# A change to a kernel

A Trainium2 kernel in Tile. Each change is traced through the code before it is run; then its result is given, and at the end why.

## The inputs

From the reference program:

~~~python
D_MODEL = 1024
BATCH = 1
SEQ = 256
DEPTH = 1
HEAD_DIM = 64
GRID_W = 64
NA_HEADS = 8
NA_KH_MAX = 8
NA_KW = 16
NA_QCB = NA_KW
NA_SPAN = 2 * NA_KW
SW_HEADS = 8
SW_KV_HEADS = 2
SW_WINDOW = 128
SW_BLOCK = 128
T5_BUCKETS = 32
T5_MAX_DIST = 128
FFN_HIDDEN = -(-8 * D_MODEL // (3 * 256)) * 256
A_W = NA_HEADS * HEAD_DIM
B_QW = SW_HEADS * HEAD_DIM
B_KVW = SW_KV_HEADS * HEAD_DIM
IN_WIDTHS = [A_W, A_W, A_W, B_QW, B_KVW, B_KVW, D_MODEL, D_MODEL]
IN_WIDTH = sum(IN_WIDTHS)
IN_SPLITS = list(np.cumsum(IN_WIDTHS)[:-1])
RMS_EPS = 1e-6
NEG_INF = -1e30
CHUNK = 64
MIX_WIDTH = D_MODEL
RET_WIDTH = MIX_WIDTH // 2
RWKV_WIDTH = MIX_WIDTH - RET_WIDTH
RET_HEADS = 4
RET_HEAD_DIM = RET_WIDTH // RET_HEADS
RWKV_HEAD_DIM = 64
RWKV_HEADS = RWKV_WIDTH // RWKV_HEAD_DIM
DECAY_LORA = 64
AAA_LORA = 64
GATE_LORA = 128
RWKV_COLS = 3 * RWKV_WIDTH + DECAY_LORA + AAA_LORA + GATE_LORA
IN_COLS = 4 * RET_WIDTH + RWKV_COLS
N_GROUPS = 4
EXPERTS_PER_GROUP = 8
TOP_K = 2
def setup_inputs(seed=0):
    out = dict(first_inputs(seed))
    for name, value in second_inputs(seed + 1).items():
        if name != "x":
            out[name + "_2"] = value
    return out
def setup_inputs(seed=0):
    import zlib
    import numpy as np
    out = dict(_drawn_inputs(seed))
    spreads = {}
    factors = {'q_norm_a': 3.502,
     'k_norm_a': 3.23,
     'q_norm_b': 4.144,
     'k_norm_b': 4.974,
     'sink_b': 6.514,
     't5_table': 3.097,
     'ret_gn_gain_2': 3.738,
     'rwkv_k_k_2': 3.939,
     'rwkv_gn_gain_2': 7.001,
     'norm2_gain_2': 2.877,
     'b_route_group_2': 8.0,
     'b_route_expert_2': 3.577,
     'final_norm_gain_2': 2.852}
    for name, (base, spread) in spreads.items():
        noise = np.random.default_rng([zlib.crc32(name.encode()), seed]).standard_normal(out[name].shape)
        drawn = base * np.exp(spread * noise) if base else spread * noise
        out[name] = __import__('jax').numpy.asarray(drawn.astype(out[name].dtype))
    for name, factor in factors.items():
        out[name] = (out[name] * factor).astype(out[name].dtype)
    return out
~~~

## The kernel

This version passes the check below. Parts that the changes do not touch are left out, as marked.

~~~python
import math
from contextlib import ExitStack
import numpy as np
import concourse.bass as bass
import concourse.tile as tile
from concourse import mybir
from concourse._compat import with_exitstack
from concourse.masks import make_identity
F32 = mybir.dt.float32
F32R = mybir.dt.float32r
I32 = mybir.dt.int32
AF = mybir.ActivationFunctionType
ALU = mybir.AluOpType
AX = mybir.AxisListType
PSUM = bass.MemoryType.PSUM
DRAM = bass.MemoryType.DRAM
D, T, TT, KC = 1024, 256, 2, 8
H = 8
FF = 2816
# ... lines 20 to 26 stand in the diff
    def tok(name, nk, c0, n, size):
        m = size // n
        plan.extend((name, k, min(m, nk - k), c0, n) for k in range(0, nk, m))
    def feat(name, nk, c0, n, size):
        w = size // nk
        plan.extend((name, 0, nk, c, w) for c in range(c0, c0 + n, w))
    for c0 in (0, 512, 1024, 1536):
        tok("w_in", 8, c0, 512, U1)
    tok("w_in", 8, 2048, 256, U1)
    feat("w_in", 8, 2304, 2048, U1)
    for c0 in (0, 512):
        for b in "ab":
            feat("w_branch_" + b, 4, c0, 512, U1)
    for c0 in (0, 512):
        tok("w_out", 8, c0, 512, U1)
    for c0 in range(0, FF, 256):
        for w in ("w_gate", "w_up"):
            feat(w, 8, c0, 256, U1)
    for c0 in (0, 512):
        tok("w_down", 22, c0, 512, U1)
    for c0, n in ((3584, 256), (2560, 512), (3072, 512), (2048, 512)):
        feat("w_in_2", 8, c0, n, 1024)
    for c0 in range(0, 2048, 512):
        tok("w_in_2", 8, c0, 512, 1024)
    plan.extend(("w_out_2", k, 2, c0, 512) for k4 in (0, 4) for c0 in (0, 512) for k in (k4, k4 + 2))
    return plan
def constants():
    c = {}
    col = np.arange(64)
    start = np.clip(col - 8, 0, 48)[:, None]
    ok = (col[None, :] >= start) & (col[None, :] < start + 16)
    c["na_mask"] = np.tile(np.where(ok, 0.0, NEG).astype(np.float32), (2, 1))
    rel = np.arange(-255, 257)
    n = np.abs(rel)
    large = 8 + (np.log(np.maximum(n, 1) / 8) / np.log(128 / 8) * 8).astype(np.int32)
    bucket = (rel > 0) * 16 + np.where(n < 8, n, np.minimum(large, 15))
    c["t5_hot"] = (np.arange(128)[:, None] == bucket[None, :]).astype(np.float32)
    c["t5_mask"] = np.where(n <= 128, 0.0, NEG).astype(np.float32)
    half = np.arange(64, dtype=np.float32)
    inv = np.float32(10000.0) ** (-half / np.float32(64))
    ang = np.arange(T, dtype=np.float32)[:, None] * inv[None, :]
    cos, sin = np.cos(ang), np.sin(ang)
    rope = np.stack([np.concatenate([cos, cos], 1), np.concatenate([-sin, sin], 1)], 1)
    c["rope"] = np.ascontiguousarray(rope.reshape(TT, 128, 2, 128).transpose(1, 0, 2, 3).astype(np.float32))
    i = np.arange(T)
    key, qry = i[:, None], i[None, :]
    w = []
    for h in range(4):
        lg = math.log(1.0 - 2.0 ** (-5.0 - h))
        same, past = key // 64 == qry // 64, key // 64 < qry // 64
        w.append(np.where(same | past, np.exp(lg * np.abs(qry - key)), 0.0))
    w = np.stack(w)
    w = np.concatenate([w[:, :128], w[:, 128:, 128:]], 2).transpose(1, 0, 2)
    c["ret_w"] = np.ascontiguousarray(w.astype(np.float32))
    s, t = np.arange(128)[:, None], np.arange(128)[None, :]
    same = s // 64 == t // 64
    upto, before = same & (s <= t), same & (s < t)
    cols = [upto * -math.exp(-0.5), before * -math.exp(-0.5),
            np.tile(before[:64, :64], (2, 1)), np.tile(upto[:64, :64], (2, 1))]
    for b in (16, 32):
        cols.append((s // (2 * b) == t // (2 * b)) & (s % (2 * b) < b) & (t % (2 * b) >= b))
    p = np.arange(128)
    for ch in range(4):
        cols.append(np.arange(H)[None, :] == 2 * ch + p[:, None] // 64)
    for ch in range(4):
        cols.append(p[:, None] == 2 * ch + p[None, :] // 64)
    for sgn in (1.0, -1.0):
        for hf in range(2):
            cols.append((p[:, None] // 64 == hf) * sgn)
    cols.append(np.tile(np.eye(16).reshape(1, 256), (128, 1)))
    cols.append(p[:, None] // 16 == np.arange(8)[None, :])
    c["mix"] = np.ascontiguousarray(np.concatenate(cols, 1).astype(np.float32))
    e = np.zeros((128, 204), np.float32)
    e[:, 0:4] = 4 - np.arange(4)
    e[:, 4:36] = 32 - np.arange(32)
    e[:, 36:68] = np.arange(32) - 4096
    e[:, 68:196] = (p[:, None] < p[None, :]) - 4096 * np.eye(128)
    e[:, 196:200] = p[:, None] // 32 == np.arange(4)
    e[:, 200:204] = NEG
    c["moe"] = e
    return c
@with_exitstack
def model(ctx: ExitStack, tc: tile.TileContext, a: dict, out: bass.AP):
    nc = tc.nc
    V, S, G, PE, SP = nc.vector, nc.scalar, nc.gpsimd, nc.tensor, nc.sync
    def pool(name, bufs=1, st=ctx, **k):
# ... lines 113 to 132 left out
    G.memset(mhalf, -0.5)
    ones = cp.tile([128, 128], F32, name="ones")
    nc.gpsimd.memset(ones, 1.0)
    def row_bcast(ap, n, name, p=cp):
        t = p.tile([128, n], F32, name=name)
        SP.dma_start(t, bass.AP(tensor=ap.tensor, offset=ap.offset, ap=[[0, 128], [1, n]]))
        return t
    def rsqrt(ss, n, scale, eps, name, op=ALU.add):
        v = sm.tile([128, n], F32, name=name + "v", bufs=2)
        V.tensor_scalar(v, ss, scale, eps, op0=ALU.mult, op1=op)
# ... lines 143 to 146 left out
        V.tensor_scalar(z.bitcast(I32), v.bitcast(I32), 1, None, op0=ALU.logical_shift_right)
# ... lines 148 to 157 left out
    class Weights:
# ... lines 159 to 163 left out
        def load(self, *key):
            if key not in self.loaded:
                n = key[2] * key[4]
                r = self.loaded[key] = self.raw.tile([128, self.size], F32, name="raw")[:, :n]
                SP.dma_start(r, bass.AP(tensor=a["dense"].tensor, offset=a["dense"].offset + where[key], ap=[[n, 128], [1, n]]))
# ... lines 169 to 179 left out
        def token_major(self, name, nk, c0, n, xh, xl):
            o = [acc(), acc()]
            step = self.size // n
            for k0 in range(0, nk, step):
                m = min(step, nk - k0)
                h, l = self.block(name, k0, m, c0, n)
                for t in range(TT):
                    ts = slice(t * 128, t * 128 + 128)
                    for k in range(m):
                        for i, (x_, w_) in enumerate(((xh, h), (xh, l), (xl, h))):
# ... lines 190 to 192 left out
        def feature_major(self, name, nk, c0, n, xh, xl):
            step = self.size // nk
            for c in range(c0, c0 + n, step):
                h, l = self.block(name, 0, nk, c, step)
                for j in range(step // 128):
# ... lines 198 to 201 left out
                    js = slice(j * 128, j * 128 + 128)
                    for k in range(nk):
                        for i, (x_, w_) in enumerate(((xh, h), (xl, h), (xh, l))):
# ... lines 205 to 207 left out
    def split(src, hi, lo, first=S, second=V):
        if first is S:
            S.activation(hi, src, AF.Copy)
# ... lines 211 to 214 left out
    desc4, desc32, slot = ce[:, 0:4], ce[:, 4:36], ce[:, 36:68]
# ... lines 216 to 218 left out
    def router_operands():
        SP.dma_start(ce, a["moe"])
        SP.dma_start(wr, a["w_route"].rearrange("(k p) e -> p k e", p=128))
        SP.dma_start(br, bass.AP(tensor=a["b_route"].tensor, offset=a["b_route"].offset, ap=[[0, 128], [1, 36]]))
    class Normed:
# ... lines 224 to 230 left out
        def part(self, t, g):
            ts, ks = slice(t * 128, t * 128 + 128), slice(4 * g, 4 * g + 4)
# ... lines 233 to 236 left out
            V.tensor_tensor(z, p.rearrange("p (k q) -> p k q", k=4), self.gain[:, ks, None].to_broadcast([128, 4, 128]),
# ... lines 238 to 241 left out
            S.activation(j, x[:, t, g * 512:(g + 1) * 512], AF.Square, scale=D ** -0.5, accum_out=self.ss[:, t, g:g + 1])
        def factors(self, rows=True):
            v = sm.tile([128, TT], F32, name="nrv", bufs=2)
            V.scalar_tensor_tensor(v, self.ss[:, :, 0], 1e-6, self.ss[:, :, 1], op0=ALU.add, op1=ALU.add)
            if not rows:
                self.rs = sm.tile([128, TT], F32, name="nry", bufs=2)
                G.tensor_tensor(self.rs, v, mhalf.to_broadcast([128, TT]), op=ALU.pow)
                return
            self.rs = newton(v, TT, "nr")
# ... lines 251 to 253 left out
            for t in range(TT):
                V.tensor_scalar(d[:, t], ident, self.rs[:, t:t + 1], None, op0=ALU.mult)
                PE.matmul(p[:, t * 128:(t + 1) * 128], ones, d[:, t], start=True, stop=True)
            S.activation(self.rb, p[:, :T], AF.Copy)
        def times_rows(self, z, o):
            V.tensor_tensor(z, o, self.rb[:, None, :].to_broadcast([128, 2, T]), op=ALU.mult)
# ... lines 260 to 262 left out
    for t in range(TT):
        for g in range(2):
            gs = slice(g * 512, g * 512 + 512)
            SP.dma_start(x[:, t, gs], a["x"][0, t * 128:(t + 1) * 128, gs])
            if t + g == 0:
                SP.dma_start(gains, a["gains"])
# ... lines 269 to 272 left out
    at = pool("attn", 1, b1)
    aw = pool("attw", 2, b1)
    def q8(shape, dt, name):
        return at.tile(shape, dt, name=name, tag="q8", bufs=2)
# ... lines 277 to 289 left out
    SP.dma_start(mask, a["na_mask"])
    def head_norm_rows(o, nh, name, swap=False):
        ss = sm.tile([128, TT, nh], F32, name="hss", bufs=2)
        qs = []
        for t in range(TT):
# ... lines 295 to 297 left out
            f = nm.rs[:, t:t + 1]
            if swap:
                for s in range(2):
                    S.activation(q[:, s::2, :], o3[:, 4 * s:4 * s + 4], AF.Copy, scale=f)
            else:
                S.activation(q, o3, AF.Copy, scale=f)
# ... lines 304 to 306 left out
        rs = rsqrt(ss.rearrange("p t h -> p (t h)"), TT * nh, 1.0 / 64, 1e-6, "h" + name)
        for t in range(TT):
            V.tensor_tensor(qs[t], qs[t], rs[:, t * nh:(t + 1) * nh, None].to_broadcast([128, nh, 64]), op=ALU.mult)
# ... lines 310 to 316 left out
    for s in range(2):
        z = slice((1 - s) * 64, (1 - s) * 64 + 64)
        G.memset(qTa[z, s::2, :], 0.0)
        G.memset(qTb[z, s * 4:s * 4 + 4, :], 0.0)
    def q_rows(c0, pairs):
        return head_norm_rows(wt.token_major("w_in", KC, c0, 512, xh, xl), H, "q", pairs)
    def q_side(qs, qT, gcol, pairs):
        for t, q in enumerate(qs):
# ... lines 325 to 328 left out
            for s in range(2):
                r = slice(s * 64, s * 64 + 64)
                dst = qT[r, s::2, t * 128:(t + 1) * 128] if not pairs else qT[r, 4 * s:4 * s + 4, t * 128:(t + 1) * 128]
                S.activation(dst, p3[r], AF.Copy, scale=hg[r, gcol:gcol + 1])
# ... lines 333 to 340 left out
    def write_rows_a():
        rp = a["rpb_t"]
        SP.dma_start(bass.AP(tensor=rows_a.tensor, offset=rows_a.offset, ap=[[64 * (pitch - 1), 4], [pitch, 64], [1, n_a]]),
                     bass.AP(tensor=rp.tensor, offset=rp.offset, ap=[[32 * 31, 4], [0, 64], [1, n_a]]))
    def t5_operands():
        G.memset(tab, 0.0)
        SP.dma_start(tab[:32], a["t5_table"])
        SP.dma_start(hot, a["t5_hot"])
        SP.dma_start(tmask[:H], bass.AP(tensor=a["t5_mask"].tensor, offset=a["t5_mask"].offset, ap=[[0, 8], [1, 512]]))
    def read_bias_a(t):
        st = at.tile([128, 1025], F32, name="stage", tag="sg_" + "ab"[t])
        SP.dma_start(st, bass.AP(tensor=rows_a.tensor, offset=rows_a.offset + 128 * t * (pitch - 1) + 63,
                                 ap=[[pitch - 1, 128], [1, 1025]]))
        G.tensor_tensor(bias_a[:, t].rearrange("p h (r c) -> p (h r) c", r=4),
                        bass.AP(tensor=st.tensor, offset=st.offset, ap=[st.ap[0], [31, 32], [1, 64]]),
                        mask[:, None, :].to_broadcast([128, 32, 64]), op=ALU.add)
    def write_row_b():
# ... lines 358 to 360 left out
        SP.dma_start(row_b, trow[:H])
    def write_rows_b():
        SP.dma_start(rows_b, bass.AP(tensor=row_b.tensor, offset=row_b.offset, ap=[[0, 128], [1, 4096]]))
    def read_bias_b():
        SP.dma_start(bias_b, bass.AP(tensor=rows_b.tensor, offset=rows_b.offset + 127, ap=[[4095, 128], [512, 8], [1, 384]]))
    def k_rows():
        return head_norm_rows(wt.token_major("w_in", KC, 512, 512, xh, xl), H, "k")
    def k_side(qs):
        for t, q in enumerate(qs):
# ... lines 370 to 372 left out
            S.activation(kTa[:, :, t * 128:(t + 1) * 128], p.rearrange("p (j q) -> p j q", j=4), AF.Copy, scale=hg[:, 1:2])
    def project_va():
        o = wt.token_major("w_in", KC, 1024, 512, xh, xl)
        for t in range(TT):
            S.activation(va[:, t], o[t], AF.Copy, scale=nm.rs[:, t:t + 1])
    def kv_rows():
        o = wt.token_major("w_in", KC, 2048, 256, xh, xl)
        for t in range(TT):
            S.activation(vb[:, t], o[t][:, 128:256], AF.Copy, scale=nm.rs[:, t:t + 1])
        return head_norm_rows(o, 2, "kb")
    def kb_side(qs):
        for t, q in enumerate(qs):
            p = tps()
            PE.transpose(p[:, :128], q, ident)
            S.activation(kTb[:, t * 128:(t + 1) * 128], p[:, :128], AF.Copy, scale=hg[:, 3:4])
# ... lines 388 to 390 left out
    def scores(b, h):
# ... lines 392 to 395 left out
        for t in range(TT):
            PE.matmul(p[:, t * T:(t + 1) * T], qT[:, h, t * 128:(t + 1) * 128], k, start=True, stop=True)
            bias = bias_a[:, t, h] if b == "a" else bias_b[:, h, 128 - 128 * t:384 - 128 * t]
            V.tensor_tensor_reduce(out=sc[:, t], in0=p[:, t * T:(t + 1) * T], in1=bias, scale=1.0,
# ... lines 400 to 412 left out
    def values(b, h, sc, po):
# ... lines 414 to 418 left out
        S.activation(pT, pt.rearrange("p (k q) -> p k q", k=2), AF.Copy)
# ... lines 420 to 426 left out
    def gather_values(b, j):
        po = acc()
        for i, sc in enumerate(pend.pop((b, j))):
# ... lines 430 to 455 left out
    wt.engines = [(S, V), (V, G)]
    fill = [lambda b=b, c0=c0, e=e: gate(b, c0, e) for b, c0 in (("a", 2304), ("b", 3328)) for e in range(0, KC, 2)]
    pairs = [(b, j) for b in "ab" for j in range(4)]
    for i, f in enumerate(fill):
# ... lines 460 to 468 left out
    wt.engines = [(S, V), (S, G)]
    yh = q8([128, KC, T], F32R, "yh")
    yl = q8([128, KC, T], F32R, "yl")
    for g in range(2):
        for (f, oa), (_, ob) in zip(*(wt.feature_major("w_branch_" + b, 4, g * 512, 512, *oT[b]) for b in "ab")):
# ... lines 474 to 477 left out
            G.tensor_tensor(ya, ya, yb, op=ALU.add)
            split(ya, yh[:, e:e + 2, :], yl[:, e:e + 2, :])
    def add_rows(w, nk, xh, xl, then):
        for g in range(2):
            o = wt.token_major(w, nk, g * 512, 512, xh, xl)
            for t in range(TT):
                s = slice(g * 512, g * 512 + 512)
# ... lines 485 to 496 left out
    for f in range(0, NF, 2):
        (_, og), = wt.feature_major("w_gate", KC, f * 128, 256, nm.xh, nm.xl)
        (_, ou), = wt.feature_major("w_up", KC, f * 128, 256, nm.xh, nm.xl)
        sl = fw.tile([128, 2, T], F32, name="sl")
        up = fw.tile([128, 2, T], F32, name="up")
        nm.times_rows(sl, og)
        S.activation(sl, sl, AF.Silu)
        nm.times_rows(up, ou)
        G.tensor_tensor(sl, up, sl, op=ALU.mult)
        split(sl, uh[:, f:f + 2, :], ul[:, f:f + 2, :])
    wt.engines = [(S, V), (S, G)]
# ... lines 508 to 518 left out
    mw = pool("mixw", 2, m1)
# ... lines 520 to 527 left out
    SP.dma_start(cm, a["mix"])
# ... lines 529 to 534 left out
    SP.dma_start(vrow, a["vecs"])
# ... lines 536 to 542 left out
    G.memset(ups[64:128, 0], 0.0)
    G.memset(ups[0:64, 1], 0.0)
    SP.dma_start(ups[0:64, 0], a["rwkv_w_up_2"][0])
    SP.dma_start(ups[64:128, 1], a["rwkv_a_up_2"][0])
    SP.dma_start(gup, a["rwkv_g_up_2"][0])
    w0 = w2([128, 512], "w0")
    SP.dma_start(w0, bass.AP(tensor=a["rwkv_w0_2"].tensor, offset=a["rwkv_w0_2"].offset, ap=[[0, 128], [1, 512]]))
    def shifted(f, c0, nch, m0):
        fs = mw.tile([128, 4, T + 1], F32, name="fs", bufs=1)
        G.memset(fs[:, :nch, 0:1], 0.0)
        for j, o in wt.feature_major("w_in_2", KC, c0, nch * 128, xh, xl):
            nm.times_rows(fs[:, j:j + 2, 1:], o)
            G.tensor_tensor(f[:, j:j + 2], fs[:, j:j + 2, :T], fs[:, j:j + 2, 1:], op=ALU.subtract)
# ... lines 556 to 576 left out
    for t in range(TT):
        o = sps()
        PE.matmul(o, lora[:, 1, t * 128:(t + 1) * 128], gup, start=True, stop=True)
        S.activation(gg[:, t], o, AF.Copy)
    for c in range(4):
        S.activation(sq[:, c], kf[:, c], AF.Square, scale=kk_g[:, c:c + 1])
        G.tensor_scalar(u[:, c], kf[:, c], kk_g[:, c:c + 1], None, op0=ALU.mult)
    for c in range(4):
# ... lines 585 to 590 left out
        S.activation(q3(pinv), o4[:, :, 0], AF.Exp, scale=-1.0)
# ... lines 592 to 602 left out
    half = lambda s: slice(s * 64, s * 64 + 64)
    for c in range(4):
        S.activation(sq[:, c], ag[:, c], AF.Identity, bias=ka1[:, c:c + 1], scale=ka_g[:, c:c + 1])
    G.tensor_tensor(kf, kf, sq, op=ALU.mult)
# ... lines 607 to 610 left out
    S.activation(kn[:H, 0], p[:H, :T], AF.Copy)
# ... lines 612 to 618 left out
    G.tensor_tensor(u, u, ag, op=ALU.mult)
# ... lines 620 to 626 left out
    for t in range(TT):
        uv[t] = r4([128, 2, 512], f"uv{t}")
        G.memset(uv[t], 0.0)
# ... lines 630 to 632 left out
        for s in range(2):
            S.activation(uv[t][half(s), s], p[half(s)], AF.Copy)
# ... lines 635 to 639 left out
    SP.dma_start(rope, a["rope"])
    ret_g = row_bcast(a["ret_gn_gain_2"], 512, "ret_g", mr)
    def rotate(c0):
        o = wt.token_major("w_in_2", KC, c0, 512, xh, xl)
        ys = []
        for t in range(TT):
# ... lines 646 to 648 left out
            o3, f = o[t].rearrange("p (h d) -> p h d", h=4), nm.rs[:, t:t + 1]
            for i in range(2):
                V.scalar_tensor_tensor(z[:, :, i * 64:(i + 1) * 64], o3[:, :, (1 - i) * 64:(2 - i) * 64], f,
                                       sn[:, None, i * 64:(i + 1) * 64].to_broadcast([128, 4, 64]), op0=ALU.mult, op1=ALU.mult)
            V.scalar_tensor_tensor(y, o3, f, cs[:, None, :].to_broadcast([128, 4, 128]), op0=ALU.mult, op1=ALU.mult)
            G.tensor_tensor(y, y, z, op=ALU.add)
            ys.append(y)
        return ys
    def rotated(ys, dst, scale):
        for t in range(TT):
# ... lines 659 to 661 left out
            S.activation(dst[:, :, t * 128:(t + 1) * 128], p.rearrange("p (h q) -> p h q", h=4), AF.Copy, scale=scale)
    def project_values():
        o = wt.token_major("w_in_2", KC, 1024, 512, xh, xl)
        for t in range(TT):
            S.activation(rv[:, t], o[t], AF.Copy, scale=nm.rs[:, t:t + 1])
    def project_gate():
        o = wt.token_major("w_in_2", KC, 1536, 512, xh, xl)
        for t in range(TT):
            S.activation(rg[:, t], o[t], AF.Silu, scale=nm.rs[:, t:t + 1])
            G.tensor_tensor(rg[:, t], rg[:, t], ret_g, op=ALU.mult)
# ... lines 672 to 683 left out
    for g in range(2):
        for t in range(TT):
            et[g, t] = mw.tile([128, 4, 64], F32, name="et", bufs=4)
            om = sps()
            for s in range(2):
# ... lines 689 to 691 left out
                tq = slice(t * 128 + s * 64, t * 128 + s * 64 + 64)
# ... lines 693 to 696 left out
                am = mw.tile([128, 4, 64], F32, name="am")
                V.tensor_tensor(am, o3[:, :, 0:64], smask[:, None, 0:64].to_broadcast([128, 4, 64]), op=ALU.mult)
                V.tensor_tensor(sc[t][:, s, 4 * g:4 * g + 4], o3[:, :, 64:128], smask[:, None, 64:128].to_broadcast([128, 4, 64]), op=ALU.mult)
                G.tensor_copy(et[g, t][b], am[b])
# ... lines 701 to 703 left out
            S.activation(rr[:, g, t], om[:, :T].rearrange("p (j v) -> p j v", j=4), AF.Copy)
            for s in range(2):
                SP.dma_start(lt_d[2 * g + t, :, s, :4096].rearrange("j (p q) -> p j q", q=64), et[g, t][half(s)])
    for t in range(TT):
        bkt[t] = r4([128, 2, 512], f"bkt{t}")
        for s in range(2):
# ... lines 710 to 712 left out
            S.activation(bkt[t][:, s], p, AF.Copy)
    rq = r4([128, 4, T], "rq")
    rotated(rq_rows, rq, 1.0)
    lb = mw.tile([128, 16, 16], F32, name="lb", bufs=1)
    xb = mw.tile([128, 16, 16], F32, name="xb", bufs=1)
    tb = mw.tile([128, 256], F32, name="tb", bufs=1)
    x_d = dram.tile([128, 256], F32, name="x_d")
    SP.dma_start(lb, bass.AP(tensor=lt_d.tensor, offset=lt_d.offset, ap=[[1040, 128], [64, 16], [1, 16]]))
    V.tensor_copy(xb, eye.rearrange("p (i j) -> p i j", i=16))
    for s in range(15):
        n, m = 15 - s, s + 1
        z = tb[:, :n * m].rearrange("p (i j) -> p i j", i=n)
        V.tensor_tensor(z, lb[:, s, m:, None].to_broadcast([128, n, m]), xb[:, s:m, :m].to_broadcast([128, n, m]), op=ALU.mult)
        V.tensor_tensor(xb[:, m:, :m], xb[:, m:, :m], z, op=ALU.add)
    SP.dma_start(x_d, xb.rearrange("p i j -> p (i j)"))
# ... lines 728 to 742 left out
    def coupling(lv, g, t):
        e = em[:, 2 * g + t]
        for f in range(2):
            G.tensor_tensor(e[:, :, half(f)], et[g, t], lmask[:, lv:lv + 1, half(f)].to_broadcast([128, 4, 64]), op=ALU.mult)
    for c in chains:
        coupling(0, *c)
    for g, t in chains:
        xc = mw.tile([128, 4, 16], F32, name="xc")
        SP.dma_start(xc, bass.AP(tensor=x_d.tensor, offset=x_d.offset + (2 * g + t) * 8192, ap=[[16, 128], [2048, 4], [1, 16]]))
        xi = xis[g, t] = mw.tile([128, 4, 128], F32, name="xi", bufs=4)
        (V if t else G).tensor_tensor(xi.rearrange("p j (b q) -> p j b q", q=16), xc[:, :, None, :].to_broadcast([128, 4, 8, 16]),
                                      bmask[:, None, :, None].to_broadcast([128, 4, 8, 16]), op=ALU.mult)
    for lv in range(2):
        for g, t in chains:
            if lv == 0:
# ... lines 758 to 760 left out
                S.activation(yi[t][:, g], p.rearrange("p (j q) -> p j q", j=4), AF.Copy)
            pp[g, t] = w2([128, 4, 128], "pp")
            S.activation(pp[g, t], four(em[:, 2 * g + t], xis[g, t]), AF.Copy)
# ... lines 764 to 770 left out
    w_g, w_u, w_d = (a[n + "_2"][0] for n in ("w_gate", "w_up", "w_down"))
    rings, turn, ahead = [], [], {}
    pieces = ((0, 512), (512, 384), (896, 128))
    by_piece = [(w_d.tensor.name, e, 1) for e in range(28, 32)]
    def rows_of(w, e, c):
        v = w[e] if isinstance(e, int) else w[bass.ds(e, 1)].rearrange("o r f -> (o r) f")
        if w is not w_d:
# ... lines 778 to 782 left out
    def expert_rows(w, e, c):
        key = w.tensor.name, e, c
        if key not in ahead:
            v = rows_of(w, e, c)
            r = rings[len(turn) % RING].tile([128, 2048], F32, name="mw")
            turn.append(key)
            ahead[key] = r.rearrange("p (k f) -> p k f", k=v.shape[1])
            if key not in by_piece:
                SP.dma_start(ahead[key], v)
        return ahead[key]
    loads = [(w, 4 * q + e, c) for q in range(8) for w in (w_g, w_u, w_d) for c in range(2) for e in range(4)]
    def prefetch():
        for key in loads[:len(rings)]:
# ... lines 796 to 800 left out
    def more_rings(n, st=ctx):
        for _ in range(n):
            rings.append(pool(f"ring{len(rings)}", 1, st, side="right"))
        prefetch()
    def centred_rows(y, o, nh, d, eps, name, gain, quick):
        z = w2([128, nh, d], "cz")
        m = sm.tile([128, nh], F32, name=name + "m", bufs=2)
        V.tensor_reduce(m, o, axis=AX.X, op=ALU.add)
        V.tensor_scalar(m, m, -1.0 / d, None, op0=ALU.mult)
        V.tensor_tensor(y, o, m[:, :, None].to_broadcast([128, nh, d]), op=ALU.add)
        S.activation(z, y, AF.Square)
        V.tensor_reduce(m, z, axis=AX.X, op=ALU.add)
        v = sm.tile([128, nh], F32, name=name + "v", bufs=2)
        V.tensor_scalar(v, m, 1.0 / d, eps, op0=ALU.mult, op1=ALU.add)
        if quick:
            rs = sm.tile([128, nh], F32, name=name + "y", bufs=2)
            G.tensor_tensor(rs, v, mhalf.to_broadcast([128, nh]), op=ALU.pow)
        else:
            rs = newton(v, nh, name)
        V.tensor_tensor(y, y, rs[:, :, None].to_broadcast([128, nh, d]), op=ALU.mult)
        V.tensor_tensor(y, y, gain, op=ALU.mult)
    gn = row_bcast(a["rwkv_gn_gain_2"], 512, "gn", mp)
    mw = pool("ret_w", 1, mret)
    rw = mw.tile([128, 4, 384], F32, name="ret_w")
    SP.dma_start(rw, a["ret_w"])
    mixh = xt_p.tile([128, KC, T], F32R, name="mixh", tag="xh")
    mixl = xt_p.tile([128, KC, T], F32R, name="mixl", tag="xl")
    def to_mixed(y, t, k0):
# ... lines 829 to 831 left out
        ts = slice(t * 128, t * 128 + 128)
        split(p.rearrange("p (k q) -> p k q", k=4), mixh[:, k0:k0 + 4, ts], mixl[:, k0:k0 + 4, ts])
    state, yr, bv = {}, {}, {}
    def recur(t, fill=()):
# ... lines 836 to 841 left out
        for s in range(2):
            j = 2 * t + s
            b = half(1 - s)
            tq = slice(t * 128 + s * 64, t * 128 + s * 64 + 64)
# ... lines 846 to 862 left out
            if j < 3:
                new = mp.tile([128, 4, 64], F32, name="state", bufs=2)
                o = sps()
                for h in range(H):
                    hs = slice(h * 64, h * 64 + 64)
# ... lines 868 to 874 left out
                if j < 2:
                    decayed = mp.tile([128, 4, 64], F32, name="decayed", bufs=1)
                    G.tensor_tensor(decayed, new, pend[:, :, j + 1:j + 2].to_broadcast([128, 4, 64]), op=ALU.mult)
                state[j + 1] = new, decayed
            for h in range(H):
                hs = slice(h * 64, h * 64 + 64)
# ... lines 881 to 886 left out
        for s in range(2):
            G.tensor_tensor(bv[t][half(s)].rearrange("p (h d) -> p h d", h=H), uv[t][half(s), s].rearrange("p (h d) -> p h d", h=H),
                            bonus[half(s), t, :, None].to_broadcast([64, H, 64]), op=ALU.mult)
        G.tensor_tensor(bv[t], bv[t], gg[:, t], op=ALU.mult)
        G.tensor_tensor(gg[:, t], gg[:, t], gn, op=ALU.mult)
    ro = [acc(), acc()]
    for h in range(4):
        o = sps()
        hs = slice(h * 128, h * 128 + 128)
        PE.matmul(o[:, :T], rk[:, h, :128], rq[:, h, :], start=True, stop=True)
        PE.matmul(o[:, T:T + 128], rk[:, h, 128:], rq[:, h, 128:], start=True, stop=True)
        z = w2([128, 512], "rs")
# ... lines 899 to 903 left out
    for t in range(TT):
        y = w2([128, 512], "rety")
        S.activation(y, ro[t], AF.Copy)
# ... lines 907 to 909 left out
    more_rings(RINGS[0])
    mret.close()
    more_rings(RINGS[1])
# ... lines 913 to 916 left out
        V.tensor_tensor(y, y, bv[t], op=ALU.add)
# ... lines 918 to 920 left out
    def mix_out(k0, g, t):
# ... lines 922 to 926 left out
        ts = slice(t * 128, t * 128 + 128)
        for k in range(2):
            for i, (x_, w_) in enumerate(((mixh, h), (mixh, l), (mixl, h))):
# ... lines 930 to 935 left out
    more_rings(RINGS[2])
# ... lines 937 to 944 left out
    more_rings(RINGS[3], me)
# ... lines 946 to 953 left out
    for t, blocks in ((0, ((4, 0), (6, 0), (4, 1))), (1, ((4, 0), (6, 0), (4, 1))), (0, ((6, 1),)), (1, ((6, 1),))):
        for k0, g in blocks:
            mix_out(k0, g, t)
            if k0 == 6:
                s = slice(g * 512, g * 512 + 512)
# ... lines 959 to 962 left out
    for t in range(TT):
        V.scalar_tensor_tensor(lg[:, t], pl[t][:, :36], nm.rs[:, t:t + 1], br, op0=ALU.mult, op1=ALU.add)
    dn.close()
    ew = pool("moew", 1, me)
    more_rings(RINGS[4], me)
# ... lines 968 to 973 left out
    V.tensor_reduce(gm, gl, axis=AX.X, op=ALU.max)
    for t in range(TT):
        V.scalar_tensor_tensor(gw[:, t], gl[:, t], gm[:, t:t + 1], desc4, op0=ALU.is_equal, op1=ALU.mult)
    V.tensor_reduce(gi, gw, axis=AX.X, op=ALU.max)
    for t in range(TT):
        V.scalar_tensor_tensor(pen[:, t], gw[:, t], gi[:, t:t + 1], neg4, op0=ALU.not_equal, op1=ALU.mult)
    V.tensor_tensor(elm.rearrange("p t (g e) -> p t g e", e=8), el.rearrange("p t (g e) -> p t g e", e=8),
                    pen[:, :, :, None].to_broadcast([128, TT, 4, 8]), op=ALU.add)
    top, at2, i2, above, asg = wide("top", 8), wide("at2"), wide("i2", 8), wide("above"), wide("asg")
# ... lines 983 to 990 left out
    V.tensor_scalar(tied, tied, 64.0, None, op0=ALU.mult)
# ... lines 992 to 1002 left out
    def places(q, pos):
        oh = mo.tile([128, TT, 4, CAP], F32, name="oh")
        for t in range(TT):
            last = V.tensor_tensor(oh[:, t], pos[:, t, 4 * q:4 * q + 4, None].to_broadcast([128, 4, CAP]),
                                   slot[:, None, :].to_broadcast([128, 4, CAP]), op=ALU.is_equal)
        return oh, last
    oh, first = places(0, placed)
    S.activation(pos, placed, AF.Copy)
    with tc.issue_after(first.ins):
# ... lines 1012 to 1014 left out
        V.tensor_tensor(ge, gl, gm[:, :, None].to_broadcast([128, TT, 4]), op=ALU.subtract)
        S.activation(ge, ge, AF.Exp)
        gp = v2("gp")
        V.tensor_reduce(gp, ge, axis=AX.X, op=ALU.add)
        V.reciprocal(gp, gp)
        wsm = sm.tile([128, TT, 4], F32, name="wsm", bufs=1)
        V.tensor_tensor(wsm[:, :, 0], top[:, :, 1], top[:, :, 0], op=ALU.subtract)
        S.activation(wsm[:, :, 1], wsm[:, :, 0], AF.Exp)
        V.tensor_scalar(wsm[:, :, 0], wsm[:, :, 1], 1.0, None, op0=ALU.add)
        V.reciprocal(wsm[:, :, 0], wsm[:, :, 0])
        V.tensor_tensor(wsm[:, :, 2], wsm[:, :, 0], gp, op=ALU.mult)
        V.tensor_tensor(wsm[:, :, 3], wsm[:, :, 1], wsm[:, :, 2], op=ALU.mult)
        wm = wide("wm")
        for t in range(TT):
            V.tensor_scalar(wm[:, t], at2[:, t], low[:, t:t + 1], wsm[:, t, 3:4], op0=ALU.is_ge, op1=ALU.mult)
            V.scalar_tensor_tensor(wm[:, t], above[:, t], wsm[:, t, 2:3], wm[:, t], op0=ALU.mult, op1=ALU.add)
        most = sm.tile([128, 1], F32, name="most", bufs=1)
        V.tensor_reduce(most, p2[:, 0:32], axis=AX.X, op=ALU.max)
        most_i = sm.tile([128, 1], I32, name="most_i", bufs=1)
        V.tensor_copy(most_i, most)
    pst.close()
    ps_y = pool("psy", 1, space=PSUM)
    ps_g = pool("psg", 3, space=PSUM)
    ps_t = pool("pst", 1, space=PSUM)
    def strided(z):
        v = z.rearrange("p t (c q k) -> p t c k q", c=2, k=4)
        return lambda t, c, k: v[:, t, c, k]
    def gather(z, cols, xg, c):
        n = xg.shape[2]
        step = 512 // n
        for k0 in range(0, 4, step):
            p = ps_g.tile([128, 512], F32, name="gu")
            for i in range(step):
                for t in range(TT):
                    PE.matmul(p[:, i * n:(i + 1) * n], z(t, c, k0 + i), cols(t), start=(t == 0), stop=(t == 1))
            k = 4 * c + k0
            V.tensor_tensor(xg[:, k:k + step], p.rearrange("p (i s) -> p i s", i=step),
                            gains[:, 4 * KC + k:4 * KC + k + step, None].to_broadcast([128, step, n]), op=ALU.mult)
    def hidden(gate, up, f, pw):
        sl = pw.tile([128, 512], F32, name="sl")
        S.activation(sl, gate, AF.Silu, scale=f)
        hq = pw.tile([128, 4, 128], F32, name="hq")
        V.scalar_tensor_tensor(hq, up.rearrange("p (q c) -> p c q", c=4), f, sl.rearrange("p (q c) -> p c q", c=4),
                               op0=ALU.mult, op1=ALU.mult)
        p = ps_t.tile([128, 512], F32, name="pt")
        for c in range(4):
            PE.transpose(p[:, c * 128:(c + 1) * 128], hq[:, c], ident)
        hT = pw.tile([128, 4, 128], F32, name="hT")
        S.activation(hT, p.rearrange("p (c s) -> p c s", c=4), AF.Copy)
        return hT
    def slot_side(cols, wcols, mask, pw):
        p = ps_t.tile([128, 512], F32, name="pt")
        for t in range(TT):
            PE.transpose(p[:, t * 128:(t + 1) * 128], cols(t), ident)
        n = wcols(0).shape[1]
        for i, c in enumerate((wcols, lambda t: nm.rs[:, t:t + 1])):
            for t in range(TT):
                PE.matmul(p[:, T + i * n:T + i + n], cols(t), c(t), start=(t == 0), stop=(t == 1))
        oT_ = pw.tile([128, T], F32R, name="ohT")
        S.activation(oT_, p[:, :T], AF.Copy)
        sw = sm.tile([128, 2], F32, name="sw", bufs=2)
        if mask is None:
            V.tensor_copy(sw, p[:, T:T + 2])
        else:
            j = sm.tile([128, 4], F32, name="swj", bufs=2)
            V.scalar_tensor_tensor(j, p[:, T:T + n], 1.0, mask, op0=ALU.mult, op1=ALU.mult, accum_out=sw[:, 0:1])
            V.tensor_copy(sw[:, 1:2], p[:, T + n:T + n + 1])
        return oT_, sw
    def weighted(y, sw, pw):
        n = y.shape[1]
        yh_ = pw.tile([128, 512], F32R, name="ywh")[:, :n]
        yl_ = pw.tile([128, 512], F32R, name="ywl")[:, :n]
        S.activation(yh_, y, AF.Copy, scale=sw[:, 0:1])
        V.scalar_tensor_tensor(yl_, y, sw[:, 0:1], yh_.bitcast(F32), op0=ALU.mult, op1=ALU.subtract)
        return yh_, yl_
    yacc = [[ps_y.tile([128, 512], F32, name=f"yacc{t}{i}") for i in range(2)] for t in range(TT)]
    x_rows = strided(x)
    for q in range(NE // 4):
        last = q == NE // 4 - 1
        cols = lambda t: oh[:, t].rearrange("p e s -> p (e s)")
        xg = ew.tile([128, KC, 128], F32, name="xg")
        pg = {}
        for n, w in (("g", w_g), ("u", w_u)):
            pg[n] = ps_g.tile([128, 512], F32, name="gu")
            for c in range(2):
# ... lines 1100 to 1107 stand in the diff
        hT = hidden(pg["g"], pg["u"], sw[:, 1:2], ew)
        if not last:
            oh, _ = places(q + 1, pos)
        else:
            g_fin = ew.tile([128, D], F32, name="g_fin", tag="xg")
            for c in range(2):
                d = ew.tile([128, 4, 128], F32, name="hq")
                p = ps_t.tile([128, 512], F32, name="pt")
                for k in range(4):
                    V.tensor_scalar(d[:, k], ident, gains[:, 5 * KC + 4 * c + k:5 * KC + 4 * c + k + 1], None, op0=ALU.mult)
                    PE.matmul(p[:, k * 128:(k + 1) * 128], ones, d[:, k], start=True, stop=True)
                S.activation(g_fin[:, c * 512:(c + 1) * 512], p, AF.Copy)
        if last:
            break
        py = [ps_g.tile([128, 512], F32, name="gu") for _ in range(2)]
        for c in range(2):
            ws = [expert_rows(w_d, 4 * q + e, c) for e in range(4)]
            for k in range(2):
                for i in range(2):
                    for e in range(4):
                        PE.matmul(py[i][32 * e:32 * e + 32], hT[:, 2 * c + k, 32 * e:32 * e + 32],
                                  ws[e][:, k, i * 512:(i + 1) * 512], start=(c + k == 0), stop=(c == 1 and k == 1),
                                  tile_position=(0, 32 * e))
        for i in range(2):
            yh_, yl_ = weighted(py[i], sw, ew)
            for t in range(TT):
                for n, z in enumerate((yh_, yl_)):
                    PE.matmul(yacc[t][i], oT_[:, t * 128:(t + 1) * 128], z, start=(q == 0 and n == 0), stop=(q == NE // 4 - 2 and n == 1))
    ws = [[expert_rows(w_d, 28 + e, c) for e in range(4)] for c in range(2)]
    for c0, n in pieces[1:]:
        for e in range(4):
            SP.dma_start(ws[1][e][:, :, c0 - 512:c0 - 512 + n], w_d[28 + e].rearrange("(p k) f -> p k f", k=4)[:, :, c0:c0 + n])
    fin, fing = (rings[(len(loads) + i) % RING].tile([128, 2048], F32, name="mw").rearrange("p (t d) -> p t d", t=2) for i in range(2))
    ss = sm.tile([128, TT, len(pieces)], F32, name="ssf", bufs=1)
    v = sm.tile([128, TT], F32, name="nrv", bufs=2)
    for i in range(2):
# ... lines 1144 to 1155 stand in the diff
                S.activation(j[:, :n], z, AF.Square, scale=D ** -0.5, accum_out=ss[:, t, i:i + 1])
        if i == 1:
# ... lines 1158 to 1170 stand in the diff
        if short:
            ys = [ew.tile([128, 512], F32, name="ywh")[:, :n]]
            S.activation(ys[0], py, AF.Copy, scale=sw[:, 0:1])
        else:
            ys = weighted(py, sw, ew)
        for t in range(TT):
            for z in ys:
# ... lines 1178 to 1184 stand in the diff
        extra = extra.rearrange("p (t d) -> p t d", t=2)
        xg = xg.rearrange("p (k s) -> p k s", k=KC)
        gate = spare[:, :512]
        of = spare[:, 512:1024].rearrange("p (t s) -> p t s", t=2)
        slots = spare[:, 1024:1024 + T]
        left, wleft = (spare2[:, 64 * i:64 * i + 64].rearrange("p (t e) -> p t e", t=2) for i in range(2))
        tmp = spare2[:, 128:192].rearrange("p (t e) -> p t e", t=2)
        V.memset(extra, 0.0)
        V.tensor_copy(left, pos)
        V.tensor_copy(wleft, wm)
        for j in range(T // CAP):
            V.tensor_scalar(slots[:, j * CAP:(j + 1) * CAP], slot, float((j + 1) * CAP), None, op0=ALU.add)
        def rows(w, e, c, i):
            r = rings[i].tile([128, 2048], F32, name="mw")
            v = rows_of(w, e, c)
            r = r.rearrange("p (k f) -> p k f", k=v.shape[1])
            SP.dma_start(r, v)
            return r
        with tc.For_i(0, NE, 1) as e:
            wg, wu, wd = ([rows(w, e, c, 5 + 2 * i + c) for c in range(2)] for i, w in enumerate((w_g, w_u, w_d)))
            for t in range(TT):
                V.tensor_scalar(of[:, t], slots, left[:, t, 0:1], None, op0=ALU.is_equal)
            for c in range(2):
                gather(x_rows, lambda t: of[:, t], xg, c)
            for m in range(2):
                ms = slice(m * 128, m * 128 + 128)
                oT_, sw = slot_side(lambda t: of[:, t, ms], lambda t: wleft[:, t, 0:1], None, ew)
                for w in (wg, wu):
                    p = ps_g.tile([128, 512], F32, name="gu")
                    for k in range(KC):
                        PE.matmul(p, xg[:, k, ms], w[k // 4][:, k % 4], start=(k == 0), stop=(k == KC - 1))
                    if w is wg:
                        V.tensor_copy(gate, p)
                hT = hidden(gate, p, sw[:, 1:2], ew)
                for i in range(2):
                    py = ps_g.tile([128, 512], F32, name="gu")
                    for c in range(4):
                        PE.matmul(py, hT[:, c], wd[c // 2][:, c % 2, i * 512:(i + 1) * 512], start=(c == 0), stop=(c == 3))
                    yh_, yl_ = weighted(py, sw, ew)
                    for t in range(TT):
                        p = ps_t.tile([128, 512], F32, name="pt")
                        for n, z in enumerate((yh_, yl_)):
                            PE.matmul(p, oT_[:, t * 128:(t + 1) * 128], z, start=(n == 0), stop=(n == 1))
                        xs = extra[:, t, i * 512:(i + 1) * 512]
                        V.tensor_tensor(xs, xs, p, op=ALU.add)
            for z in (left, wleft):
                V.tensor_copy(tmp[:, :, 1:], z[:, :, 1:])
# ... lines 1232 to 1248 stand in the diff
    row = lambda n: ins[n].reshape(-1, 128)
    ins["vecs"] = np.concatenate([row(n + "_2") for n in ("rwkv_mu", "rwkv_a0", "rwkv_k_k", "rwkv_k_a", "rwkv_r_k")])
    ins["gains"] = np.concatenate([ins.pop(n)[0].reshape(KC, 128).T for n in ("norm_mix", "norm_ffn", "norm1_gain_2")]
                                  + [ins["norm2_gain_2"][0].reshape(KC, 128).T,
                                     ins.pop("norm2_gain_2")[0].reshape(2, 128, 4).transpose(1, 0, 2).reshape(128, KC),
                                     ins.pop("final_norm_gain_2").reshape(KC, 128).T]
                                  + [np.tile(ins.pop(n)[0], 2)[:, None] for n in ("q_norm_a", "k_norm_a", "q_norm_b", "k_norm_b")], 1)
    rpb = np.transpose(ins.pop("rpb_a")[0], (2, 0, 1))
    pad = np.zeros(48, rpb.dtype)
    ins["rpb_t"] = np.concatenate([pad] + [rpb[:, 7 - r:11 - r].reshape(-1) for r in range(4)] + [pad])
    blocks = []
    for name, k0, nk, c0, n in dense_plan():
        w = ins[name][0][k0 * 128:(k0 + nk) * 128, c0:c0 + n]
        blocks.append(w.reshape(nk, 128, n).transpose(1, 0, 2).reshape(-1))
    ins["dense"] = np.concatenate(blocks)
    for name in {b[0] for b in dense_plan()}:
        del ins[name]
    ins["w_route"] = np.concatenate([ins.pop("w_route_group_2")[0], ins.pop("w_route_expert_2")[0]], 1)
    ins["b_route"] = np.concatenate([ins.pop("b_route_group_2")[0], ins.pop("b_route_expert_2")[0]])
    return ins
def kernel(**inputs):
# ... lines 1270 to 1276 stand in the diff
        model(tc, aps, out)
    r = run_bass_kernel_spmd(nc, [arrays], core_ids=[0])
    return r.results[0]["out_0_dram"].reshape(1, T, D)
~~~

## The check

Each version is built for the chip and then run in the instruction-level simulator with its race detector on. The run must end, and the outputs must be finite and agree with the reference within bounds. A version can fail by a data race, a semaphore race, a deadlock, NaN or inf, wrong values, a read of memory that it has not written, or a refusal by the build. The simulator fills memory that was never written with NaN and refuses most reads of bytes that still belong to an earlier tile. Tile gives a tile its slot at its first write; tiles of one tag take their slots in the order in which the code first writes them, while other ready work may be reordered; a deadlock over slots is found when the kernel is built.

## Change 1, to the kernel above

~~~diff
--- before.py
+++ after.py
@@ -20,7 +20,7 @@
 U1 = 1024
 NEG = -1e30
 RAW, PARTS = 3, 3
-RINGS = 4, 3, 2, 6, 7
+RINGS = 4, 3, 2, 6, 9
 RING = sum(RINGS)
 def dense_plan():
     plan = []
@@ -1100,8 +1100,7 @@
                 if n == "g":
                     gather(x_rows, cols, xg, c)
                 ws = [expert_rows(w, 4 * q + e, c) for e in range(4)]
-                order = [(k, e) for e in range(4) for k in range(4)] if q == 0 else [(k, e) for k in range(4) for e in range(4)]
-                for k, e in order:
+                for k, e in ((k, e) for k in range(4) for e in range(4)):
                     PE.matmul(pg[n][32 * e:32 * e + 32], xg[:, 4 * c + k, 32 * e:32 * e + 32], ws[e][:, k],
                               start=(c + k == 0), stop=(c == 1 and k == 3), tile_position=(0, 32 * e))
         oT_, sw = slot_side(cols, lambda t: wm[:, t, 4 * q:4 * q + 4], own, ew)
@@ -1144,12 +1143,12 @@
         for t in range(TT):
             c = slice(i * 512, i * 512 + 512)
             V.tensor_tensor(fin[:, t, c], x[:, t, c], yacc[t][i], op=ALU.add)
-    def squares(i):
+    def squares(i, quick):
         c0, n = pieces[i]
         for t in range(TT):
             z = fin[:, t, c0:c0 + n]
-            j = ew.tile([128, 512], F32, name="sl")
-            if i == 1:
+            j = ew.tile([128, 512], F32, name="sl" if t else "hq")
+            if i == 2 and t == 1:
                 V.tensor_tensor_reduce(out=j[:, :n], in0=z, in1=z, scale=1.0 / D, scalar=0.0, op0=ALU.mult, op1=ALU.add,
                                        accum_out=ss[:, t, i:i + 1])
             else:
@@ -1158,13 +1157,14 @@
             V.scalar_tensor_tensor(v, ss[:, :, 0], 1e-6, ss[:, :, 1], op0=ALU.add, op1=ALU.add)
         elif i == 2:
             V.tensor_tensor(v, v, ss[:, :, 2], op=ALU.add)
-        (V if i == 2 else G).tensor_tensor(fing[:, :, c0:c0 + n], fin[:, :, c0:c0 + n],
-                                           g_fin[:, None, c0:c0 + n].to_broadcast([128, TT, n]), op=ALU.mult)
+        if i < 2:
+            (G if quick else V).tensor_tensor(fing[:, :, c0:c0 + n], fin[:, :, c0:c0 + n],
+                                              g_fin[:, None, c0:c0 + n].to_broadcast([128, TT, n]), op=ALU.mult)
     for i, (c0, n) in enumerate(pieces):
         c_ = slice(c0 % 512, c0 % 512 + n)
         py = ps_g.tile([128, 512], F32, name="gu")[:, :n]
-        for e in range(4):
-            for k in range(4):
+        for k in range(4):
+            for e in range(4):
                 PE.matmul(py[32 * e:32 * e + 32], hT[:, k, 32 * e:32 * e + 32], ws[c0 // 512][e][:, k, c_],
                           start=(k == 0), stop=(k == 3), tile_position=(0, 32 * e))
         short = n <= 128
@@ -1178,7 +1178,7 @@
                 o_ = oT_[:, t * 128:(t + 1) * 128]
                 PE.matmul(yacc[t][i % 2][:, :n], o_.bitcast(F32) if short else o_, z, start=z is ys[0], stop=z is ys[-1])
             V.tensor_tensor(fin[:, t, c0:c0 + n], fin[:, t, c0:c0 + n], yacc[t][i % 2][:, :n], op=ALU.add)
-        squares(i)
+        squares(i, i == 0)
     many = nc.values_load(most_i[0:1, 0:1], min_val=0, max_val=T)
     with tc.If(many > CAP):
         extra, xg, spare, spare2 = (rings[i].tile([128, 2048], F32, name="mw") for i in range(1, 5))
@@ -1232,17 +1232,16 @@
                 V.tensor_copy(z[:, :, 0:NE - 1], tmp[:, :, 1:])
         V.tensor_tensor(fin, fin, extra, op=ALU.add)
         for i in range(len(pieces)):
-            squares(i)
+            squares(i, False)
     rs = sm.tile([128, TT], F32, name="nry", bufs=2)
     G.tensor_tensor(rs, v, mhalf.to_broadcast([128, TT]), op=ALU.pow)
-    for t in range(TT):
-        for i in range(2):
-            c = slice(i * 512, i * 512 + 512)
-            if t == 0:
-                S.activation(fing[:, t, c], fing[:, t, c], AF.Copy, scale=rs[:, t:t + 1])
-            else:
-                V.tensor_scalar(fing[:, t, c], fing[:, t, c], rs[:, t:t + 1], None, op0=ALU.mult)
-            SP.dma_start(out[t * 128:(t + 1) * 128, c], fing[:, t, c])
+    c0 = pieces[2][0]
+    for t in range(TT):
+        V.tensor_scalar(fing[:, t, 512:c0], fing[:, t, 512:c0], rs[:, t:t + 1], None, op0=ALU.mult)
+        V.scalar_tensor_tensor(fing[:, t, c0:], fin[:, t, c0:], rs[:, t:t + 1], g_fin[:, c0:], op0=ALU.mult, op1=ALU.mult)
+        SP.dma_start(out[t * 128:(t + 1) * 128, 512:], fing[:, t, 512:])
+        S.activation(fing[:, t, :512], fing[:, t, :512], AF.Copy, scale=rs[:, t:t + 1])
+        (S if t else SP).dma_start(out[t * 128:(t + 1) * 128, :512], fing[:, t, :512])
     me.close()
 def layouts(ins):
     ins = dict(ins)
@@ -1270,7 +1269,7 @@
     import concourse.bacc as bacc
     from concourse.bass_utils import run_bass_kernel_spmd
     arrays = {k: np.ascontiguousarray(v) for k, v in {**layouts({k: np.asarray(v) for k, v in inputs.items()}), **constants()}.items()}
-    nc = bacc.Bacc("TRN2", target_bir_lowering=False, num_devices=1)
+    nc = bacc.Bacc("TRN2", target_bir_lowering=False, num_devices=1, dynamic_dma_scratch_size=1024)
     aps = {k: nc.dram_tensor(k, v.shape, mybir.dt.from_np(v.dtype), kind="ExternalInput").ap() for k, v in arrays.items()}
     out = nc.dram_tensor("out_0_dram", (T, D), F32, kind="ExternalOutput").ap()
     with tile.TileContext(nc) as tc:
~~~

### Trace

1. The hunks, in order.
   - `RINGS = 4, 3, 2, 6, 9` alters `RING = sum(RINGS)`, the `more_rings(RINGS[4], me)` call and every `% RING` index. Each ring is a one-buffer pool of [128, 2048] F32, 8 KiB per partition.
   - The q == 0 special order of the gate/up matmuls goes; `pg[n]` quadrants are touched in k-then-e order.
   - `squares(i, quick)`: `j` takes tag "sl" or "hq"; the Vector square form moves from i == 1 to i == 2, t == 1.
   - `fing` is no longer written for i == 2; G or V is chosen by `quick`.
   - The last down-projection swaps its loops to k, e.
   - `squares(i, i == 0)` in the main path and `squares(i, False)` in the If.
   - The tail writes `fing[:, t, c0:]` directly from `fin`; one output DMA moves to the ACT queue.
   - `dynamic_dma_scratch_size=1024` is passed to the builder.

2. Ring arithmetic. Old sum: 4+3+2+6+7 = 22. New sum: 4+3+2+6+9 = 24. `loads` has 8 q × 3 weights × 2 c × 4 e = 192 keys, 24 per q. `r = rings[len(turn) % RING].tile(...)` puts load n in ring n % 24.
   First trip, q = 0: gate in rings 0–7, up in 8–15, down in 16–23. Middle trip, q = 4: loads 96–119, again rings 0–23. Last, q = 7: loads 168–191, gate 0–7, up 8–15, down 16–23.
   Does a ring's next tile wait on something later than itself? Load 24 takes ring 0 from load 0, whose readers are q = 0's gate matmuls. Those precede q = 1, so the chain runs forward. The body of `prefetch` is partly left out; its visible head takes `loads[:len(rings)]`, which is consistent with this.

3. `fin, fing = (rings[(len(loads) + i) % RING].tile(...) for i in range(2))`. 192 % 24 = 0, so `fin` is in ring 0 and `fing` in ring 1. In the old version 192 % 22 = 16, so they were in rings 16 and 17.
   Can `fin` take ring 0 at that point? Its former tile is load 168, gate e = 0 of q = 7, read by the gate matmuls of q = 7 into `pg["g"]`. They need nothing of `fin`, so the slot comes free. `fing` in ring 1 follows load 169 in the same way. Both first writes can proceed.

4. Who else takes rings by a fixed number? Inside the If: `extra, xg, spare, spare2 = (rings[i].tile([128, 2048], F32, name="mw") for i in range(1, 5))`. So `extra` is in ring 1, `xg` in 2, `spare` in 3, `spare2` in 4. `rows` uses `rings[i]` with i = 5 + 2·i + c, that is 5 to 10.
   Ring 1 now has two claimants: `fing` and `extra`. With 22 rings the fixed set 1–10 did not contain 16 or 17. With 24 it contains 1.

5. Is `fing` dead when `extra` is first written? `V.memset(extra, 0.0)` is the first write of `extra`. Before it, `squares(0, True)` and `squares(1, False)` write `fing[:, :, c0:c0 + n]`. After it come `squares(i, False)` inside the If, which writes `fing` again for i = 0 and 1. After the If come `V.tensor_scalar(fing[:, t, 512:c0], ...)`, the `scalar_tensor_tensor` into `fing[:, t, c0:]`, the activation on `fing[:, t, :512]` and the output DMAs.
   So `fing` is live across the whole If, and its release depends on all these accessors. The pool has one buffer (`pool(f"ring{len(rings)}", 1, st, side="right")`) and both tiles carry the name "mw", hence one slot.

6. Following the cycle. The memset of `extra` needs ring 1, held by `fing`. `fing` is released only after the output DMAs. Those come after the If, and the `fing` writes inside it come after `V.tensor_tensor(fin, fin, extra, op=ALU.add)`, which reads `extra`, which needs the memset. The chain closes on itself.
   Does the run-time condition `many > CAP` save it? No: slots are assigned while the instructions are scheduled at build, and the If body is built whatever its value. Could reordering help by writing `extra` before `fing`? Tiles of one tag are first written in code order, and `fing`'s first write stands earlier, in the main pieces loop. No order satisfies both.

7. Ring 0 for `fin`: the fixed ranges 1–4 and 5–10 leave 0 alone, so `fin` is not hit. `ws` of q = 7's down weights sits in 16–23, outside 1–10. Rings 2–10 hold gate/up weights of q = 7, whose readers all precede the If. Only ring 1 conflicts.

8. Space. Two more rings cost 16384 bytes per partition. The scratch argument leaves 1024 where the Trainium skill's SBUF page gives 16 KiB, so 15360 bytes come free if that is the default being replaced. The net is +1024 bytes. The other pool sizes are left out, so no total can be formed and this stays open. All printed DMAs are issued from SP or ACT, which do not use the SWDGE descriptor rings; a Pool DMA in unseen lines cannot be ruled out.

9. Matmul reorder. In `pg[n][32 * e:32 * e + 32]` each e owns one quadrant, with `start` at c + k == 0 and the stop at c == 1, k == 3. By the Trainium skill's PSUM page, the first-matmul clear covers bank × written quadrants, so interleaving e does not clear another group's bits. The same holds for `py` with k == 0 first per e.

10. `squares` and the tail. "hq" is [128, 4, 128] elsewhere, 2 KiB, the same size as [128, 512]; `hT` consumed its last `hq` before, and `d` in the g_fin loop is read by matmuls issued earlier.
    Is the third piece of `fing` written before the DMA? `V.scalar_tensor_tensor(fing[:, t, c0:], fin[:, t, c0:], rs[:, t:t + 1], g_fin[:, c0:], ...)` with c0 = 896 covers 896:1024. 512:896 is written by piece 1 and scaled; 0:512 by piece 0. All 1024 columns are covered. The operands are SBUF and start at partition 0, so the quadrant hazard does not arise. `S.dma_start` is a plain store on the ACT queue. The values are right in exact arithmetic.

11. Weighing. The slot cycle on ring 1 between `fing` and `extra` is certain on every schedule and is met while the kernel is built. The space question is undecided by the printed lines and ranks below it. The other hunks close. The forecast is that the build reports a deadlock over the slot of ring 1.

Verdict before the run: it deadlocks (chance of passing: 4 in 100).

### Result

The version deadlocked.

~~~text
DeadlockException: Deadlock detected!
Tile mw_7995 (needed by I-7999, InstMemset from kernel.py::1192) is waiting for a slot of tag 'mw' (without tag= or offset=, a tile's tag is its name) of pool 'ring1' (bufs=1); all of that tag's slots are held by mw_7880.
If the tiles on a line above must be live at the same time, raise bufs= for their tag or give some of them another tag.
  line 1275, in kernel: with tile.TileContext(nc) as tc:
~~~

## Trying a fix

Steps 4 to 6 found it: mw_7995 is `extra`, needed by I-7999, the `InstMemset` at line 1192, and mw_7880, which holds ring1, is `fing`. The four spare tiles need rings outside 0, 1, 5 to 10 and 16 to 23; 11 to 14 are such.

~~~diff
--- before.py
+++ after.py
@@ -1182,5 +1182,5 @@
     many = nc.values_load(most_i[0:1, 0:1], min_val=0, max_val=T)
     with tc.If(many > CAP):
-        extra, xg, spare, spare2 = (rings[i].tile([128, 2048], F32, name="mw") for i in range(1, 5))
+        extra, xg, spare, spare2 = (rings[i].tile([128, 2048], F32, name="mw") for i in range(11, 15))
         extra = extra.rearrange("p (t d) -> p t d", t=2)
         xg = xg.rearrange("p (k s) -> p k s", k=KC)
~~~

Rings 11 to 14 last held loads 179 to 182, up weights of q = 7, whose matmuls all come before the If. Nothing else claims them afterwards: `rows` keeps 5 to 10, `fin` and `fing` 0 and 1, the last down weights 16 to 23. No tile is added, so the space total stays. The remaining risk is what the deadlock hid: the scratch of 1024 bytes under unseen Pool DMAs, and the rewritten tail. Both look smaller than the fault removed. Chance of passing: 88 in 100.

The patched version passed the check.

The pass confirms that `extra` off ring 1 cures the fault without added order; no part of the change is given up. The patched version was not run on a chip. The pass does not show whether the If's body ran. In the cause, "need rings outside 0, 1, 5 to 10 and 16 to 23" overstates: readers of 16 to 23 precede the If. The `fin, fing` line could be mended instead.

## Why change 1 failed

The deciding rule comes from the code, the check's text and the message: a tag with one buffer cannot hold two tiles that must be live together, and the order of first writes follows the code. Before the change the last modulo index was 192 % 22 = 16, so `fin` and `fing` lay in rings 16 and 17, clear of the constants 1 to 10.

On a chip. The build stops while the instructions are being ordered, so no program exists and nothing reaches a chip.

The trace in hindsight. The forecast was right. Steps 2 to 6 decided it, and they hold.

Step 2 rested on the visible head of `prefetch`, whose body is left out. Step 8 left space open because the other pool sizes are left out; the patched version keeps the same `RINGS` and scratch argument, so its pass settles that the build finds room. The same pass bears out steps 9 and 10 as far as the check goes, since those lines are unchanged in it. Whether an unseen line issues a Pool DMA, which would use the smaller scratch, is still not shown. The trace named no second fault, and the runs showed none.

To carry over. When a ring count changes, recompute each modulo index and compare it with the ring numbers written as constants elsewhere, including in a conditional block, for tiles that are live across both.
